# A change to a kernel

A Trainium2 kernel in raw Bass. Each change is traced through the code before it is run; then its result is given, and at the end why.

## The inputs

From the reference program:

~~~python
D_MODEL = 2048
BATCH = 1
SEQ = 256
DEPTH = 2
EPS = 1e-5
ROPE_THETA = 500000.0
BLOCK = 128
NEG_INF = -1e30
SWA_WINDOW = 128
A_Q_HEADS = 16
A_KV_HEADS = 4
A_HEAD_DIM = 64
A_Q_COLS = A_Q_HEADS * A_HEAD_DIM
A_KV_COLS = A_KV_HEADS * A_HEAD_DIM
B_WIDTH = 1024
CONV_WIDTH = 3
IN0_SPLITS = [A_Q_COLS, A_Q_COLS + A_KV_COLS, A_Q_COLS + 2 * A_KV_COLS,
              A_Q_COLS + 2 * A_KV_COLS + B_WIDTH, A_Q_COLS + 2 * A_KV_COLS + 2 * B_WIDTH]
IN0_COLS = A_Q_COLS + 2 * A_KV_COLS + 3 * B_WIDTH
MIX0_WIDTH = A_Q_COLS + B_WIDTH
C_Q_RANK = 512
C_HEADS = 16
C_HEAD_DIM = 128
IDX_HEADS = 16
IDX_HEAD_DIM = 64
INDEX_TOPK = 256
IN1_SPLITS = [C_Q_RANK, C_Q_RANK + C_HEAD_DIM, C_Q_RANK + 2 * C_HEAD_DIM,
              C_Q_RANK + 2 * C_HEAD_DIM + IDX_HEAD_DIM]
IN1_COLS = C_Q_RANK + 2 * C_HEAD_DIM + IDX_HEAD_DIM + IDX_HEADS
UQ_COLS = C_HEADS * C_HEAD_DIM + IDX_HEADS * IDX_HEAD_DIM
MIX1_WIDTH = C_HEADS * C_HEAD_DIM
PEER_HEADS = 8
PEER_N_KEYS = 128
def setup_inputs(seed: int = 0) -> dict:
    key = jax.random.key(seed)
    ks = jax.random.split(key, 24)
    f32 = jnp.float32
    def nrm(k, shape, scale):
        return jax.random.normal(k, shape, f32) * scale
    def gain(k, n):
        return 1.0 + 0.02 * jax.random.normal(k, (n,), f32)
    return {
        'x': jax.random.normal(ks[0], (BATCH, SEQ, D_MODEL), f32),
        'positions': jnp.broadcast_to(jnp.arange(SEQ, dtype=jnp.int32), (BATCH, SEQ)),
        'norm_mix0': gain(ks[1], D_MODEL),
        'w_in0': nrm(ks[2], (D_MODEL, IN0_COLS), D_MODEL ** -0.5),
        'sinks0': nrm(ks[3], (A_Q_HEADS,), 0.5),
        'conv_w0': nrm(ks[4], (CONV_WIDTH, B_WIDTH), CONV_WIDTH ** -0.5),
        'w_out0': nrm(ks[5], (MIX0_WIDTH, D_MODEL), MIX0_WIDTH ** -0.5),
        'norm_ffn0': gain(ks[6], D_MODEL),
        'peer_wq0': nrm(ks[7], (D_MODEL, PEER_HEADS * PEER_QDIM), D_MODEL ** -0.5),
        'peer_keys0': nrm(ks[8], (PEER_HEADS, 2, PEER_N_KEYS, PEER_HALF), PEER_HALF ** -0.5),
        'peer_u0': nrm(ks[9], (PEER_EXPERTS, D_MODEL), D_MODEL ** -0.5),
        'peer_v0': nrm(ks[10], (PEER_EXPERTS, D_MODEL), 0.25),
        'norm_mix1': gain(ks[11], D_MODEL),
        'w_in1': nrm(ks[12], (D_MODEL, IN1_COLS), D_MODEL ** -0.5),
        'g_qa1': gain(ks[13], C_Q_RANK),
        'w_uq1': nrm(ks[14], (C_Q_RANK, UQ_COLS), C_Q_RANK ** -0.5),
        'w_out1': nrm(ks[15], (MIX1_WIDTH, D_MODEL), MIX1_WIDTH ** -0.5),
        'norm_ffn1': gain(ks[16], D_MODEL),
        'peer_wq1': nrm(ks[17], (D_MODEL, PEER_HEADS * PEER_QDIM), D_MODEL ** -0.5),
        'peer_keys1': nrm(ks[18], (PEER_HEADS, 2, PEER_N_KEYS, PEER_HALF), PEER_HALF ** -0.5),
        'peer_u1': nrm(ks[19], (PEER_EXPERTS, D_MODEL), D_MODEL ** -0.5),
        'peer_v1': nrm(ks[20], (PEER_EXPERTS, D_MODEL), 0.25),
        'norm_final': gain(ks[21], D_MODEL),
    }
def setup_inputs(seed=0):
    import zlib
    import numpy as np
    out = dict(_drawn_inputs(seed))
    spreads = {}
    factors = {'sinks0': 3.546, 'g_qa1': 2.877, 'norm_ffn1': 3.737, 'norm_final': 2.76}
    for name, (base, spread) in spreads.items():
        noise = np.random.default_rng([zlib.crc32(name.encode()), seed]).standard_normal(out[name].shape)
        drawn = base * np.exp(spread * noise) if base else spread * noise
        out[name] = __import__('jax').numpy.asarray(drawn.astype(out[name].dtype))
    for name, factor in factors.items():
        out[name] = (out[name] * factor).astype(out[name].dtype)
    return out
~~~

## The kernel

This version passes the check below. Parts that the changes do not touch are left out, as marked.

~~~python
from contextlib import ExitStack
import numpy as np
import concourse.bass as bass
from concourse import mybir
P = 128
D = 2048
T = 256
NB = T // P
KT_ = D // P
CH = 512
EPS = 1e-5
NEG = -1e30
# ... lines 13 to 19 left out
HEADS = 16
PEER_H = 8
PEER_K = 16
NKEY = 128
SLOTS = PEER_H * PEER_K
RING = 8
WSLOTS = 4
TRANSPOSES = [("h0", 0, 8), ("qk0", 0, 6), ("keys0", 0, 4), ("h1", 0, 4), ("h1", 1, 4), ("q0", 1, 4)] + [
# ... lines 28 to 30 left out
    (name, b, *row) for b in (0, 1)
    for name, *row in (("in1", 8, 1, 2, 0), ("uq", 6, 2, 6, 0), ("out1", 16, 1, 0, 1), ("wq1", 16, 1, 4, 0))]
CONV_ORDER = (2, 3, 4, 5, 0, 1)
HALVES = 2 * len(CONV_ORDER)
# ... lines 35 to 41 stand in the diff
def ahead(table, name, b):
    return table[:[row[:2] for row in table].index((name, b))]
def tr_before(name, b=0):
    return sum(row[2] for row in ahead(TRANSPOSES, name, b))
# ... lines 46 to 57 left out
def shared_before(phase, n=0):
    return sum(SLOTS - j for p, j in SHARED.items() if p < phase) + (max(n - SHARED[phase], 0) if phase in SHARED else 0)
def norm_before(n):
    return sum(len(blocks) for _, blocks in NORMS[:n])
def program(nc, x, positions, norm_mix0, w_in0, sinks0, conv_w0, w_out0, norm_ffn0, peer_wq0,
# ... lines 63 to 70 left out
    AX = mybir.AxisListType
    ctx = ExitStack()
    with ctx:
        def sb(name, shape, dt=fp32):
            return ctx.enter_context(nc.sbuf_tensor(name, shape, dt))
        def sem(name):
            return ctx.enter_context(nc.semaphore(name))
        X = sb("X", [P, NB, D])
        H = sb("H", [P, NB, D])
        HT = sb("HT", [P, KT_, T])
        MT = sb("MT", [P, KT_, T])
        PR = sb("PR", [P, 9216])
        A = sb("A", [P, 4096])
# ... lines 84 to 87 left out
        KT = sb("KT", [P, 1024])
        ident = sb("ident", [P, P])
        band = sb("band", [P, T])
        keep = sb("keep", [P, T])
        VB = sb("VB", [P, NB, P])
# ... lines 93 to 95 left out
        sinks = sb("sinks", [P, HEADS])
# ... lines 97 to 104 left out
        soft = sb("soft", [P, 2, 6, 4])
        iw = sb("iw", [P, NB, HEADS])
        score = sb("score", [P, T])
        max8 = sb("max8", [P, 8])
        gsum = sb("gsum", [P, 2, PEER_H])
        gate = sb("gate", [P, NB, SLOTS])
        eidx = sb("eidx", [P, NB, SLOTS], u32)
        dots16 = sb("dots16", [P, PEER_K])
        dots = sb("dots", [P, SLOTS])
        wgt = sb("wgt", [P, SLOTS])
        ps = ctx.enter_context(nc.psum_tensor("ps", [P, 8 * 512], fp32))
        def flat(t):
            return t[:, :, :].rearrange("p a b -> p (a b)")
        Hf, MTf = flat(H), flat(MT)
        QKV = PR[:, 0:3072].rearrange("p (b n) -> p b n", b=NB)
        GATES = PR[:, 3072:9216].rearrange("p (g t) -> p g t", t=T)
# ... lines 121 to 131 left out
        MTB = MTf.rearrange("p (b k t) -> p b k t", b=NB, t=P)
        MT1 = MTB[:, 0, :, :]
        QT0 = Hf[:, 2048:4096].rearrange("p (k t) -> p k t", t=T)
        rope_tmp0 = Hf[:, 0:2048].rearrange("p (k n) -> p k n", k=4)
        rope_tmp1 = MTf[:, 1024:2048].rearrange("p (k n) -> p k n", k=4)
# ... lines 137 to 144 stand in the diff
        top_s, top_i = inA(0, 2 * PEER_H, PEER_K), inA(256, 2 * PEER_H, PEER_K).bitcast(u32)
        best_s, best_j = inA(512, PEER_H, PEER_K), inA(640, PEER_H, PEER_K).bitcast(u32)
        gelu = A[:, 1280:1280 + SLOTS]
        half_j, half_i = inA(768, 2, SLOTS).bitcast(u32), inA(1024, 2, SLOTS)
# ... lines 149 to 153 left out
        rows_l0 = [PR[:, 2048:4096], PR[:, 6144:8192], A[:, 2048:4096], HTf[:, 2048:4096]]
        rows_l1 = [PR[:, 4096:6144], PR[:, 6144:8192], A[:, 2048:4096], MTf[:, 2048:4096]]
        tiles_l0 = [small(t) for t in rows_l0]
        def bank(i, n=1, w=512):
            return ps[:, i * 512:(i + n - 1) * 512 + w]
        last_h, last_x = bank(0, 4), bank(4, 4)
        part = bank(4, 2)
        diag = [t[:, at + i * P:at + (i + 1) * P] for t, at in ((KT, 512), (A, 1408)) for i in range(DIAGS // 2)]
        def landings(phase, n):
            return 16 * ((phase * SLOTS + n) // RING + 1)
        x_loaded, gain_loaded, small_loaded = sem("x_loaded"), sem("gain_loaded"), sem("small_loaded")
        keys_loaded, out_stored = sem("keys_loaded"), sem("out_stored")
        w_loaded = [sem(f"w_loaded{i}") for i in range(WSLOTS)]
        w_used = sem("w_used")
        s_loaded = [sem(f"s_loaded{i}") for i in range(WSLOTS)]
        s_used = sem("s_used")
        keys1_loaded = sem("keys1_loaded")
        consts_ready = sem("consts_ready")
        conv_done = sem("conv_done")
        angles_ready, sines_ready = sem("angles_ready"), sem("sines_ready")
        sq_done, var_ready, root_ready, h_ready = (sem("sq_done"), sem("var_ready"),
                                                   sem("root_ready"), sem("h_ready"))
        cq_sq, cq_var, cq_root, cq_ready = sem("cq_sq"), sem("cq_var"), sem("cq_root"), sem("cq_ready")
        tr_done, tr_copied = sem("tr_done"), sem("tr_copied")
# ... lines 178 to 184 stand in the diff
                                                  sem("pv_copied"))
        rs_done, best_ready, gexp_done, routed = (sem("rs_done"), sem("best_ready"),
                                                  sem("gexp_done"), sem("routed"))
        part_read = sem("part_read")
        heads_routed = sem("heads_routed")
        landed = [sem(f"landed{i}") for i in range(RING)]
        ring_free = sem("ring_free")
        dots_saved, dots_ready, gelu_ready = sem("dots_saved"), sem("dots_ready"), sem("gelu_ready")
        lifted = sem("lifted")
        wgt_ready, diag_ready, pe_freed, merged = sem("wgt_ready"), sem("diag_ready"), sem("pe_freed"), sem("merged")
        vec_step, act_step, pool_step = sem("vec_step"), sem("act_step"), sem("pool_step")
# ... lines 196 to 198 left out
        def transposes(stage, b=0):
# ... lines 200 to 208 left out
            if stage in ("q0", "q1"):
# ... lines 210 to 223 left out
            kt = KT[:, 0:2 * T].rearrange("p (g t) -> p g t", g=2)
# ... lines 225 to 229 left out
        def _(sp):
# ... lines 231 to 233 left out
            sp.dma_start(X[:, 0, :], x[0, 0:P, :]).then_inc(x_loaded, 16)
            sp.dma_start(gain[:, :], gains[0].partition_broadcast(P)).then_inc(gain_loaded, 16)
            sp.dma_start(X[:, 1, :], x[0, P:T, :]).then_inc(x_loaded, 16)
# ... lines 237 to 318 left out
        def _(pool):
            steps = [0]
            def link(ins):
                steps[0] += 1
                ins.then_inc(pool_step, 1)
                pool.wait_ge(pool_step, steps[0])
# ... lines 325 to 332 left out
            nc.gpsimd.affine_select(out=band[:, P:T], in_=band[:, P:T], compare_op=ALU.is_ge, fill=NEG,
                                    base=0, pattern=[[-1, P]], channel_multiplier=1).then_inc(consts_ready, 1)
            bg, cg, hx = (GATES[:, 8 * i:8 * i + 8, :] for i in range(3))
            tmp = Hf[:, 0:2048].rearrange("p (g t) -> p g t", t=T)
            def tap(w):
                return conv_w[:, w, :].unsqueeze(2).broadcast_to([P, 8, T])
            pool.wait_ge(small_loaded, 64)
            pool.wait_ge(half_copied, 8)
            link(nc.gpsimd.tensor_tensor(cg, cg, hx, ALU.mult))
            nc.gpsimd.tensor_tensor(hx, cg, tap(2), ALU.mult)
            link(nc.gpsimd.tensor_tensor(tmp, cg, tap(1), ALU.mult))
            link(nc.gpsimd.tensor_tensor(hx[:, :, 1:T], hx[:, :, 1:T], tmp[:, :, 0:T - 1], ALU.add))
            link(nc.gpsimd.tensor_tensor(tmp, cg, tap(0), ALU.mult))
            link(nc.gpsimd.tensor_tensor(hx[:, :, 2:T], hx[:, :, 2:T], tmp[:, :, 0:T - 2], ALU.add))
            pool.wait_ge(half_copied, HALVES)
            hx, bg = (t.rearrange("p g (b t) -> p g b t", b=NB) for t in (hx, bg))
            nc.gpsimd.tensor_tensor(MTB[:, :, 8:16, :].rearrange("p b g t -> p g b t"), hx, bg,
                                    ALU.mult).then_inc(conv_done, 1)
# ... lines 351 to 353 left out
            def gather(layer, b, table, phase):
                for n in range(SLOTS):
                    if phase == 0 and n % PEER_K == 0:
                        pool.wait_ge(heads_routed, n // PEER_K + 1)
                    pool.wait_ge(ring_free, phase * SLOTS + n + 1)
                    at = phase * SLOTS + n - RING
                    if at >= 0 and shared_before(at // SLOTS, at % SLOTS + 1):
                        pool.wait_ge(pe_freed, shared_before(at // SLOTS, at % SLOTS + 1))
# ... lines 362 to 372 left out
        def _(act):
            steps = [0]
            def link(ins):
                steps[0] += 1
                ins.then_inc(act_step, 1)
                act.wait_ge(act_step, steps[0])
            def squares(n):
                for b in NORMS[n][1]:
                    nc.scalar.activation(H[:, b, :], X[:, b, :], ACT.Square,
# ... lines 382 to 385 left out
            def copy_transposes(stage, b=0):
                n0 = tr_before(stage, b)
                for n, (srcs, dst) in enumerate(transposes(stage, b)):
                    act.wait_ge(tr_done, n0 + n + 1)
                    nc.scalar.copy(dst, bank(n, w=len(srcs) * P).rearrange("p (g n) -> p g n", n=P)).then_inc(tr_copied, 1)
            def copy_queries(name):
                m0 = chunk_before(name)
                with act.Fori(0, 2) as i:
                    for c in range(2):
                        act.wait_ge(chunk_done, i * 2 + (m0 + c + 1))
                        src = bank(4 * ((m0 + c) % 2), 4).rearrange("p (g n) -> p g n", n=512)[:, :, 0:P]
                        nc.scalar.copy(PQT[:, bass.ds(i * 8 + c * 4, 4), :], src).then_inc(chunk_copied, 1)
            def copy_all_queries(layer, b):
                act.wait_ge(chunk_done, chunk_before(f"wq{layer}", b) + 1)
# ... lines 400 to 415 stand in the diff
                if layer == 1 or q >= 2:
                    act.wait_ge(pv_done, q - 1 + layer)
                src = bank(2, 2).rearrange("p (h n) -> p h n", h=4)[:, :, 0:nk * P]
                nc.scalar.copy(PT[layer][pr][:, :, 0:nk * P], src).then_inc(pt_copied, 1)
# ... lines 420 to 422 left out
                nc.scalar.copy(dst, bank(4 + pr, w=n * P).rearrange("p (h n) -> p h n", h=n)).then_inc(pv_copied, 1)
            def gate_exp(layer, b):
                act.wait_ge(best_ready, layer * NB + b + 1)
                nc.scalar.activation(gate[:, b, :], gate[:, b, :], ACT.Exp).then_inc(gexp_done, 1)
            def gelus(layer, b):
                act.wait_ge(dots_ready, layer * NB + b + 1)
                nc.scalar.activation(gelu[:, :], dots[:, :], ACT.Gelu).then_inc(gelu_ready, 1)
            def diagonals(phase, n0, n1):
                act.wait_ge(wgt_ready, (phase + 1) // 2)
                for n in range(n0, n1):
                    k = shared_before(phase, n)
                    if k >= DIAGS:
                        act.wait_ge(pe_freed, k - DIAGS + 1)
                    nc.scalar.activation(diag[k % DIAGS], ident[:, :], ACT.Identity,
                                         scale=wgt[:, n:n + 1]).then_inc(diag_ready, 1)
# ... lines 438 to 442 left out
            nc.scalar.activation(cosT[:, :, :], ang[:, :, :], ACT.Sin, scale=0.5).then_inc(sines_ready, 1)
            for c in range(3):
                act.wait_ge(chunk_done, c + 1)
                for b in range(NB):
                    last = nc.scalar.copy(QKV[:, b, c * CH:(c + 1) * CH], bank(4 * (c % 2) + b))
                last.then_inc(chunk_copied, 1)
            def copy_half(n):
                act.wait_ge(half_done, n + 1)
                g = 4 * CONV_ORDER[n // 2] + 2 * (n % 2)
                nc.scalar.copy(GATES[:, g:g + 2, :], bank(6 + n % 2).rearrange("p (g t) -> p g t", t=T)
# ... lines 453 to 463 left out
            for b in range(NB):
# ... lines 465 to 473 left out
                if b:
                    gelus(0, 0)
                    diagonals(1, SHARED[1], 88)
                gate_exp(0, b)
                if b:
                    diagonals(1, 88, SLOTS)
            for b in range(NB):
# ... lines 481 to 484 left out
                nc.scalar.copy(C1[:, 0:CH], bank(0)).then_inc(chunk_copied, 1)
                nc.scalar.copy(VB[:, b, :], bank(1)[:, P:2 * P])
                nc.scalar.copy(C1[:, CH:IN1_COLS], bank(1, w=IN1_COLS - CH)).then_inc(chunk_copied, 1)
                act.wait_ge(chunk_copied, copied_before("uq", b))
                nc.scalar.activation(A[:, 0:CH], C1[:, 0:CH], ACT.Square,
# ... lines 490 to 492 left out
                copy_transposes("cq", b)
                m0 = chunk_before("uq", b)
                for c in range(6):
                    if c in (0, 4):
# ... lines 497 to 502 stand in the diff
                gelus(b, 1 - b)
                copy_transposes("keys1", b)
                act.wait_ge(chunk_added, added_after("out1", b))
# ... lines 506 to 514 stand in the diff
            act.wait_ge(merged, 3)
            squares(7)
            for c in range(4):
                nc.scalar.copy(bank(4 + c), X[:, 1, c * CH:(c + 1) * CH]).then_inc(lifted, 1)
            gelus(1, 1)
            act.wait_ge(ring_free, RING + 8 * SLOTS)
# ... lines 521 to 524 left out
        def _(pe):
            def transpose_stage(stage, b=0):
                n0 = tr_before(stage, b)
                banks = transposes(stage, b)
                for n, (srcs, dst) in enumerate(banks):
                    for i, s in enumerate(srcs):
                        last = nc.tensor.transpose(ps[:, n * 512 + i * P:n * 512 + (i + 1) * P], s, ident[:, :])
# ... lines 532 to 536 left out
            def chunk_tile(m, tile, lhs, k0, count, width=CH, tokens=None):
                for k in range(tile.shape[1]):
                    kk = k0 + k
                    flags = dict(start=(kk == 0), stop=(kk == count - 1))
                    if tokens:
                        for g in range(4):
                            last = nc.tensor.matmul(bank(4 * (m % 2) + g, w=tokens), tile[:, k, g * P:(g + 1) * P],
                                                    lhs[:, kk, :], **flags)
                    else:
                        for b in range(lhs.shape[2] // P):
                            last = nc.tensor.matmul(bank(4 * (m % 2) + b, w=width), lhs[:, kk, b * P:(b + 1) * P],
                                                    tile[:, k, 0:width], **flags)
                return last
            def conv_half(n):
# ... lines 551 to 553 left out
                for g in (0, 1):
                    at = (6 + n % 2) * 512 + g * T
                    for t in range(2):
                        slot = (n0 + t) % WSLOTS
                        pe.wait_ge(w_loaded[slot], 16 * ((n0 + t) // WSLOTS + 1))
                        for k in range(8):
                            c = (n % 2 * 2 + g) * P
                            last = nc.tensor.matmul(ps[:, at:at + T], wtile(slot)[:, k, c:c + P], HT[:, 8 * t + k, :],
# ... lines 562 to 581 left out
            def whole_rows(name, b, rows, lhs, bank0=4):
                n = tiles_before(name, b)
                for k in range(KT_):
                    pe.wait_ge(s_loaded[n % WSLOTS], 16 * (n // WSLOTS + 1))
                    for c in range(4):
                        last = nc.tensor.matmul(bank(bank0 + c), lhs[:, k, :], rows[n % WSLOTS][:, c * CH:(c + 1) * CH],
# ... lines 588 to 591 left out
            def all_queries(layer, b, rows):
                whole_rows(f"wq{layer}", b, rows, HT1, 0)
                n0, c0 = tr_before(f"q{layer}", b), copied_before(f"wq{layer}", b)
                for n, (srcs, dst) in enumerate(transposes(f"q{layer}", b)):
                    pe.wait_ge(chunk_copied, c0 + n + 1)
                    for i, t in enumerate(srcs):
                        last = nc.tensor.transpose(ps[:, n * 512 + i * P:n * 512 + (i + 1) * P], t, ident[:, :])
                    last.then_inc(tr_done, 1)
                pe.wait_ge(tr_copied, n0 + 4)
# ... lines 601 to 607 stand in the diff
                    if layer == 0:
                        r = 64 * (h % 2)
                        lhs = QT0[r:r + 64, h // 2, b * P:(b + 1) * P]
# ... lines 611 to 617 stand in the diff
                pe.wait_ge(prob_ready, q + 1)
                if q >= 1:
                    pe.wait_ge(pt_copied, q)
                for i in range(4):
                    for kb in range(nk):
                        last = nc.tensor.transpose(ps[:, 1024 + i * T + kb * P:1024 + i * T + (kb + 1) * P],
                                                   SC[layer][pr][:, i, kb * P:(kb + 1) * P], ident[:, :])
                last.then_inc(pt_done, 1)
# ... lines 626 to 628 left out
                for i in range(4):
                    h = 4 * g + HEAD_OF_PLACE[layer][i]
                    for kb in range(nk):
                        if layer == 0:
                            r = 64 * (h % 2)
                            c = (4 + pr) * 512 + (h % 4 // 2) * P
                            o = ps[r:r + 64, c:c + P]
                            lhs = QKV[:, kb, 1280 + g * 64:1280 + (g + 1) * 64]
                        else:
                            o = ps[:, (4 + pr) * 512 + i * P:(4 + pr) * 512 + (i + 1) * P]
                            lhs = VB[:, kb, :]
                        last = nc.tensor.matmul(o, lhs, PT[layer][pr][:, i, kb * P:(kb + 1) * P],
                                                start=(kb == 0), stop=(kb == nk - 1))
                last.then_inc(pv_done, 1)
            def attention(layer, q0, n):
                scores(layer, q0)
                for q in range(q0, q0 + n):
                    if q + 1 < q0 + n:
# ... lines 647 to 651 left out
                pe.wait_ge(pv_copied, q0 + n)
            def weigh_part(phase):
                n0 = SHARED[phase]
                for n in range(n0, SLOTS):
# ... lines 656 to 658 left out
                    for c in range(2):
                        at = DVE_COLS + c * CH
                        last = nc.tensor.matmul(bank(4 + c), diag[k % DIAGS], ring[:, n % RING, at:at + CH],
                                                start=(n == n0), stop=(n == SLOTS - 1))
                    last.then_inc(pe_freed, 1)
            def key_scores(keys, count, phase):
                for g in range(2 * PEER_H):
                    last = nc.tensor.matmul(ps[:, g * NKEY:(g + 1) * NKEY], PQT[:, g, :], keys[:, g, :],
# ... lines 667 to 670 left out
            def queries_and_scores():
                n, m0, c0 = tiles_before("wq0", 0), chunk_before("wq0"), copied_before("wq0")
                for c in range(4):
# ... lines 674 to 681 left out
                    for g in range(4):
                        at = 2048 * ((m0 + c) % 2) + g * NKEY
                        last = nc.tensor.matmul(ps[:, at:at + NKEY], PQT[:, 4 * c + g, :], PKT0[:, 4 * c + g, :],
# ... lines 685 to 719 left out
            for b in range(NB):
# ... lines 721 to 723 left out
                for q in range(8):
                    pe.wait_ge(s_loaded[n % WSLOTS], 16 * (n // WSLOTS + 1))
                    for k in range(2):
                        for c, width in enumerate((CH, IN1_COLS - CH)):
                            at = k * IN1_COLS + c * CH
                            last = nc.tensor.matmul(bank(c, w=width), HT1[:, 2 * q + k, :],
# ... lines 730 to 738 left out
                for k in range(4):
                    pe.wait_ge(s_loaded[n % WSLOTS], 16 * (n // WSLOTS + 1))
                    for c in range(4):
                        last = nc.tensor.matmul(bank(c), MT1[:, k, :], rows_l1[n % WSLOTS][:, c * CH:(c + 1) * CH],
# ... lines 743 to 746 left out
                for q in range(2):
                    pe.wait_ge(s_loaded[n % WSLOTS], 16 * (n // WSLOTS + 1))
                    for k in range(2):
                        for c in range(2):
                            at = k * 1024 + c * CH
                            last = nc.tensor.matmul(bank(4 + c), MT1[:, 2 * q + k, :],
                                                    rows_l1[n % WSLOTS][:, at:at + CH],
                                                    start=(q == k == 0), stop=(q == k == 1))
                    last.then_inc(s_used, 1)
                    n += 1
                chunk_ends(s_used, WSLOTS + n)
# ... lines 758 to 763 stand in the diff
                    for i in range(4):
                        h = 4 * g + HEAD_OF_PLACE[0][i]
                        r = 64 * (h % 2)
                        at = (g % 2) * 1024 + i * T
# ... lines 768 to 773 stand in the diff
                pe.wait_ge(keys1_loaded, 16 * (b + 1))
                pe.wait_ge(chunk_added, added_after("out1", b))
                transpose_stage("keys1", b)
                pe.wait_ge(h_ready, norm_before(5 + 2 * b))
# ... lines 778 to 781 left out
        def _(dve):
            steps = [0]
            V = nc.vector
            def link(ins):
                steps[0] += 1
                ins.then_inc(vec_step, 1)
                dve.wait_ge(vec_step, steps[0])
            V.memset(max8[:, :], 0.0).then_inc(ring_free, RING)
            V.memset(wgt[:, :], 0.0).then_inc(chunk_added, 2)
            def inverse_root(bs, width, summed, n_sum, var, root, n):
                st = [stat[:, i, bs] for i in range(6)]
                dve.wait_ge(summed, n_sum)
                link(V.tensor_scalar(st[1], st[0], 1.0 / width, EPS, ALU.mult, ALU.add))
                V.reciprocal(st[2], st[1]).then_inc(var, 1)
                dve.wait_ge(root, n)
                link(V.tensor_tensor(st[4], st[3], st[3], ALU.mult))
                link(V.tensor_tensor(st[4], st[4], st[1], ALU.mult))
                link(V.tensor_scalar(st[4], st[4], -0.5, 1.5, ALU.mult, ALU.add))
                link(V.tensor_tensor(st[5], st[3], st[4], ALU.mult))
            def norm(n):
# ... lines 802 to 805 left out
                for b in blocks:
                    V.scalar_tensor_tensor(out=H[:, b, :], in0=last_x if n == 8 else X[:, b, :],
                                           scalar=stat[:, 5, b:b + 1],
                                           in1=gain[:, :], op0=ALU.mult, op1=ALU.mult).then_inc(h_ready, 1)
                dve.wait_ge(h_ready, norm_before(n + 1))
            def rope(v, cos, sin, tmp):
# ... lines 812 to 816 left out
                cs = cos[:, :, 0:HALF_ROT:step].unsqueeze(2).broadcast_to(shape)
                sn = sin[:, :, 0:HALF_ROT:step].unsqueeze(2).broadcast_to(shape)
                t = [tmp[:, i, 0:blocks * heads * half].rearrange("p (b h d) -> p b h d", b=blocks, h=heads)
                     for i in range(4)]
                V.tensor_tensor(t[0], a, cs, ALU.mult)
                V.tensor_tensor(t[1], b_, sn, ALU.mult)
                V.tensor_tensor(t[2], b_, cs, ALU.mult)
# ... lines 824 to 857 stand in the diff
                link(last)
                yield
                for g in range(groups):
                    last = V.max_index(idxs[:, g, 0:8], vals[:, g, 0:8], src[:, g, :])
                yield
                for g in range(groups):
                    last = V.match_replace(left[:, g, :], vals[:, g, 0:8], src[:, g, :], TAKEN)
# ... lines 865 to 869 left out
                yield
# ... lines 871 to 873 left out
                yield
# ... lines 875 to 877 left out
            def experts(b, h0, heads, s, rest, cand, spare, hot, first=False, read=None):
                hs, slots = slice(h0, h0 + heads), slice(h0 * PEER_K, (h0 + heads) * PEER_K)
                n = heads * PEER_K
                g0, G = 2 * h0, 2 * heads
                yield from top16(G, top_s[:, g0:g0 + G, :], top_i[:, g0:g0 + G, :], s, rest, read)
                yield
# ... lines 884 to 886 left out
                link(V.tensor_tensor(cand.rearrange("p (h a b) -> p h a b", a=PEER_K, b=PEER_K),
                                     ts[:, :, 0, :].unsqueeze(3).broadcast_to(grid),
                                     ts[:, :, 1, :].unsqueeze(2).broadcast_to(grid), ALU.add))
                yield from top16(heads, best_s[:, hs, :], best_j[:, hs, :], cand.rearrange("p (h n) -> p h n", h=heads),
                                 spare.rearrange("p (h n) -> p h n", h=heads))
                yield
                if h0 + heads == PEER_H:
                    gt = gate[:, b, :].rearrange("p (h k) -> p h k", k=PEER_K)
                    V.tensor_tensor(gt, best_s[:, :, :], best_s[:, :, 0:1].broadcast_to([P, PEER_H, PEER_K]),
                                    ALU.subtract).then_inc(best_ready, 1)
                bj = best_j[:, hs, :].rearrange("p h k -> p (h k)")
                V.tensor_single_scalar(half_j[:, 0, slots], bj, 4, ALU.logical_shift_right)
                link(V.tensor_single_scalar(half_j[:, 1, slots], bj, 15, ALU.bitwise_and))
                for c in range(2):
                    if c:
                        yield
                    link(V.tensor_tensor(hot.rearrange("p (s a) -> p s a", a=PEER_K),
                                         half_j[:, c, slots].unsqueeze(2).broadcast_to([P, n, PEER_K]),
                                         iota16[:, :].unsqueeze(1).broadcast_to([P, n, PEER_K]), ALU.is_equal))
                    link(V.tensor_tensor(spare.rearrange("p (h k a) -> p h k a", k=PEER_K, a=PEER_K),
                                         hot.rearrange("p (h k a) -> p h k a", k=PEER_K, a=PEER_K),
                                         ti[:, :, c, :].unsqueeze(2).broadcast_to(grid), ALU.mult))
                    link(V.reduce_sum(half_i[:, c, slots], spare.rearrange("p (s a) -> p s a", a=PEER_K), AX.X))
                last = V.scalar_tensor_tensor(out=eidx[:, b, slots], in0=half_i[:, 0, slots], scalar=float(NKEY),
                                              in1=half_i[:, 1, slots], op0=ALU.mult, op1=ALU.add)
# ... lines 912 to 915 left out
            def gates(layer, b):
                gt = gate[:, b, :].rearrange("p (h k) -> p h k", k=PEER_K)
                dve.wait_ge(gexp_done, layer * NB + b + 1)
                link(V.reduce_sum(gsum[:, 0, :], gt, AX.X))
                link(V.reciprocal(gsum[:, 1, :], gsum[:, 0, :]))
                V.tensor_tensor(gt, gt, gsum[:, 1, :].unsqueeze(2).broadcast_to([P, PEER_H, PEER_K]),
                                ALU.mult).then_inc(routed, 1)
# ... lines 923 to 949 left out
            def dot(b, phase, i, s, to):
                dve.wait_ge(ring_free, i * PEER_K + (phase * SLOTS + s + RING))
                dve.wait_ge(landed[s % RING], i * 32 + 16 * (phase * SLOTS // RING + s // RING + 1))
                V.tensor_tensor_reduce(out=junk, in0=ring[:, s % RING, :],
                                       in1=last_h if phase == 6 else H[:, b, :], scale=1.0, scalar=0.0,
                                       op0=ALU.mult, op1=ALU.add, accum_out=to).then_inc(ring_free, 1)
            def weigh(b, phase, i, s, weight):
                dve.wait_ge(ring_free, i * PEER_K + (phase * SLOTS + s + RING))
                dve.wait_ge(landed[s % RING], i * 32 + 16 * (phase * SLOTS // RING + s // RING + 1))
                cols = DVE_COLS if i * PEER_K + s >= SHARED.get(phase, SLOTS) else D
                acc = last_x if phase == 7 else X[:, b, 0:cols]
                V.scalar_tensor_tensor(out=acc, in0=ring[:, s % RING, 0:cols], scalar=weight, in1=acc,
                                       op0=ALU.mult, op1=ALU.add).then_inc(ring_free, 1)
            def expert_dots(layer, b, phase, between=None):
                o = layer * NB + b
                if between:
                    for n in range(SLOTS):
# ... lines 967 to 969 left out
                else:
                    with dve.Fori(0, PEER_H) as i:
# ... lines 972 to 976 left out
                        dve.wait_ge(ring_free, i * PEER_K + (phase * SLOTS + PEER_K + RING))
                        V.tensor_copy(dots[:, bass.ds(i * PEER_K, PEER_K)], dots16[:, :]).then_inc(dots_saved, 1)
                    dve.wait_ge(dots_saved, PEER_H + 1)
                dve.wait_ge(ring_free, (phase + 1) * SLOTS + RING)
                V.tensor_copy(wgt[:, 0:1], dots[:, 0:1]).then_inc(dots_ready, 1)
                dve.wait_ge(gelu_ready, o + 1)
                V.tensor_tensor(wgt[:, :], gelu[:, :], gate[:, b, :], ALU.mult).then_inc(wgt_ready, 1)
                dve.wait_ge(wgt_ready, o + 1)
            def expert_sum(b, phase, between=None):
                if between:
                    for n in range(SLOTS):
# ... lines 988 to 994 left out
                dve.wait_ge(ring_free, (phase + 1) * SLOTS + RING)
                if phase in SHARED:
                    dve.wait_ge(pe_freed, shared_before(phase, SLOTS))
                    cols = X[:, b, DVE_COLS:D]
                    V.tensor_tensor(cols, part, cols, ALU.add).then_inc(merged, 1)
# ... lines 1000 to 1004 left out
            V.tensor_copy(sinks[:, :].rearrange("p (g o e) -> p g o e", o=2, e=2),
                          sinks_in[:, :].rearrange("p (g e o) -> p g o e", o=2, e=2))
            for i in range(HALF_ROT):
                inv = float(np.float32(ROPE_THETA) ** np.float32(-i * 2.0 / (2 * HALF_ROT)))
                last = V.tensor_scalar(ang[:, :, i], pos_f[:, :], inv, None, ALU.mult)
# ... lines 1010 to 1013 left out
            c3 = float(np.float32(2 * np.pi - c1 - c2))
            link(V.tensor_scalar(turns[:, :, :], ang[:, :, :], float(1 / (2 * np.pi)), magic, ALU.mult, ALU.add))
            link(V.tensor_scalar(turns[:, :, :], turns[:, :, :], magic, None, ALU.subtract))
            for c in (c1, c2, c3):
                link(V.scalar_tensor_tensor(out=ang[:, :, :], in0=turns[:, :, :], scalar=-c, in1=ang[:, :, :],
                                            op0=ALU.mult, op1=ALU.add))
            V.tensor_scalar(ang[:, :, :], ang[:, :, :], 3.1415925, -3.1415925, ALU.min, ALU.max).then_inc(angles_ready, 1)
            dve.wait_ge(sines_ready, 1)
            link(V.tensor_tensor(cosT[:, :, :], cosT[:, :, :], cosT[:, :, :], ALU.mult))
            link(V.tensor_scalar(cosT[:, :, :], cosT[:, :, :], -2.0, 1.0, ALU.mult, ALU.add))
            dve.wait_ge(chunk_copied, 3)
            rope(QKV[:, :, 0:1280].rearrange("p b (h d) -> p b h d", d=64), cosT[:, :, :], sinT[:, :, :], rope_tmp0)
            kd = kdup[:, :].rearrange("p (b g n) -> p b g n", b=NB, g=4)
            for b in range(NB):
                for c in range(2):
                    last = V.tensor_copy(kd[:, b, :, c * 64:(c + 1) * 64],
# ... lines 1030 to 1040 stand in the diff
                    dve.wait_ge(chunk_done, i * 2 + (m0 + c + 1))
                    cols = X[:, 0, bass.ds(i * 1024 + c * CH, CH)]
                    V.tensor_tensor(cols, bank(4 * ((m0 + c) % 2)), cols, ALU.add).then_inc(chunk_added, 1)
            dve.wait_ge(chunk_added, added_before("out0") + 4)
# ... lines 1045 to 1061 stand in the diff
                inverse_root(slice(b, b + 1), Q_RANK, cq_sq, b + 1, cq_var, cq_root, b + 1)
                V.scalar_tensor_tensor(out=C1[:, 0:CH], in0=C1[:, 0:CH], scalar=stat[:, 5, b:b + 1],
                                       in1=gain_q[:, :], op0=ALU.mult, op1=ALU.mult).then_inc(cq_ready, 1)
                yield
# ... lines 1066 to 1070 left out
                yield
# ... lines 1072 to 1074 left out
                for c in range(2):
                    V.tensor_copy(ikdup[:, c * 64:(c + 1) * 64], C1[:, 768:832])
                V.tensor_scalar(iw[:, b, :].rearrange("p (g o e) -> p g o e", o=2, e=2),
                                C1[:, 832:848].rearrange("p (g e o) -> p g o e", o=2, e=2),
# ... lines 1079 to 1103 stand in the diff
                yield
                dve.wait_ge(chunk_added, added_after(f"out{layer}", b))
                norm(4 + 2 * b if layer else 2)
                yield
                yield from route(layer, b)
            def block_pieces(b):
                yield from mix_pieces(b)
                yield
                yield from out_pieces(1, b)
            def paced(pieces, at, finish=True):
                def between(place):
                    if place in at:
                        next(pieces, None)
                    if finish and place == SLOTS // 4 - 1:
# ... lines 1118 to 1125 stand in the diff
                yield from out_pieces(0, 1)
            pieces = first_pieces()
            expert_dots(0, 0, 0, paced(pieces, tuple(range(9)) + (11, 12), finish=False))
            expert_sum(0, 1, paced(pieces, range(0, 26, 2)))
            for b in range(NB):
                pieces = block_pieces(b)
                expert_dots(b, 1 - b, 2 + 2 * b, paced(pieces, MIX_AT, finish=False))
                expert_sum(1 - b, 3 + 2 * b, paced(pieces, OUT_AT))
# ... lines 1134 to 1142 left out
def kernel(**inputs):
# ... lines 1144 to 1151 left out
    args.append(nc.dram_tensor("out", (1, T, D), mybir.dt.float32, kind="ExternalOutput").ap())
# ... lines 1153 to 1155 left out
~~~

## The check

Each version is built for the chip and then run in the instruction-level simulator with its race detector on. The run must end, and the outputs must be finite and agree with the reference within bounds. A version can fail by a data race, a semaphore race, a deadlock, NaN or inf, wrong values, a read of memory that it has not written, or a refusal by the build. The simulator fills memory that was never written with NaN and refuses most reads of bytes that still belong to an earlier tile.

## Change 1, to the kernel above

~~~diff
--- before.py
+++ after.py
@@ -35,7 +35,7 @@
 CONV_BESIDE = [(2, 3), (4, 5), (6,), (7,), (8,), (9,), (10,), (11,)]
 NORMS = [(0, (0, 1)), (1, (0,)), (1, (1,)), (2, (0,)), (3, (0,)), (2, (1,)), (3, (1,)),
          (4, (0,)), (4, (1,))]
-SHARED = {1: 4, 3: 40, 5: 40}
+SHARED = {1: 4, 3: 24, 5: 24}
 DVE_COLS = 1024
 DIAGS = 8
 HEAD_OF_PLACE = [(0, 2, 1, 3), (0, 1, 2, 3)]
@@ -137,8 +137,7 @@
         SC = [[A[:, 0:1024], A[:, 1024:2048]], [A[:, 0:1024]] * 2]
         PT = [[A[:, 2048:3072], A[:, 3072:4096]], [A[:, 1024:2048]] * 2]
         SC, PT = ([[t.rearrange("p (h k) -> p h k", h=4) for t in pair] for pair in both] for both in (SC, PT))
-        IXL = A[:, 0:1024].rearrange("p (h k) -> p h k", h=4)
-        ixsum = A[:, 1024:1024 + T]
+        IXL = [t.rearrange("p (h k) -> p h k", h=4) for t in (A[:, 0:1024], MTf[:, 1024:2048])]
         junk = kdup[:, :].bitcast(bf16)
         def inA(at, groups, n):
             return A[:, at:at + groups * n].rearrange("p (g n) -> p g n", n=n)
@@ -178,7 +177,8 @@
         chunk_done, chunk_copied, chunk_added = sem("chunk_done"), sem("chunk_copied"), sem("chunk_added")
         half_done, half_copied = sem("half_done"), sem("half_copied")
         roped = sem("roped")
-        ix_done, ix_read = sem("ix_done"), sem("ix_read")
+        ix_done, ix_read, ix_weights, ix_summed = sem("ix_done"), sem("ix_read"), sem("ix_weights"), sem("ix_summed")
+        keep_ready, den_ready = sem("keep_ready"), sem("den_ready")
         sc_done, sc_read, exp_done, prob_ready = (sem("sc_done"), sem("sc_read"), sem("exp_done"),
                                                   sem("prob_ready"))
         pt_done, pt_copied, pv_done, pv_copied = (sem("pt_done"), sem("pt_copied"), sem("pv_done"),
@@ -400,16 +400,37 @@
                 for c in range(4):
                     nc.scalar.copy(Q1[:, c * CH:(c + 1) * CH], bank(c)).then_inc(chunk_copied, 1)
                 copy_transposes(f"q{layer}", b)
+            def relu_index(b):
+                n = (b + 1) * P
+                for g in range(4):
+                    act.wait_ge(ix_done, 4 * b + g + 1)
+                    if g >= 2:
+                        act.wait_ge(ix_summed, 4 * b + g - 1)
+                    src = bank(2 * (g % 2), 2).rearrange("p (h k) -> p h k", h=4)[:, :, 0:n]
+                    nc.scalar.activation(IXL[g % 2][:, :, 0:n], src, ACT.Relu).then_inc(ix_read, 1)
+                    for i in range(4):
+                        last = nc.scalar.activation(diag[4 * (g % 2) + i], ident[:, :], ACT.Identity,
+                                                    scale=iw[:, b, 4 * g + i:4 * g + i + 1])
+                    last.then_inc(ix_weights, 1)
             def exps(layer, q):
                 act.wait_ge(sc_read, q + 1)
                 pr, nk = q % 2, (q % 8) // 4 + 1
                 s = SC[layer][pr]
+                if layer:
+                    act.wait_ge(pt_done, q)
                 for h in range(4):
-                    last = nc.scalar.activation(s[:, h, 0:nk * P], s[:, h, 0:nk * P], ACT.Exp,
+                    src = ps[:, h * T:h * T + nk * P] if layer else s[:, h, 0:nk * P]
+                    last = nc.scalar.activation(s[:, h, 0:nk * P], src, ACT.Exp, scale=float(P) ** -0.5 if layer else 1.0,
                                                 bias=soft[:, pr, 0, h:h + 1], accum_out=soft[:, pr, 1, h:h + 1])
                 if layer == 0:
                     last = nc.scalar.activation(soft[:, pr, 3, :], soft[:, pr, 2, :], ACT.Exp)
                 last.then_inc(exp_done, 1)
+                if layer:
+                    act.wait_ge(den_ready, q - 7)
+                    for h in range(4):
+                        last = nc.scalar.activation(s[:, h, 0:nk * P], s[:, h, 0:nk * P], ACT.Identity,
+                                                    scale=soft[:, pr, 5, h:h + 1])
+                    last.then_inc(prob_ready, 1)
             def copy_out(layer, q):
                 pr, b, g, nk = q % 2, (q % 8) // 4, q % 4, (q % 8) // 4 + 1
                 act.wait_ge(pt_done, q + 1)
@@ -497,6 +518,7 @@
                         act.wait_ge(chunk_done, m0 + 1 + c // 4)
                     nc.scalar.copy(UQ[:, c * CH:(c + 1) * CH], bank(c)).then_inc(chunk_copied, 1)
                 copy_transposes("qk1", b)
+                relu_index(b)
                 for q in range(8 + 4 * b, 12 + 4 * b):
                     exps(1, q)
                     copy_out(1, q)
@@ -506,9 +528,9 @@
                 squares(4 + 2 * b)
                 copy_transposes("h3", b)
                 copy_all_queries(1, b)
-                diagonals(3 + 2 * b, SHARED[3 + 2 * b], 104)
+                diagonals(3 + 2 * b, SHARED[3 + 2 * b], 100)
                 gate_exp(1, b)
-                diagonals(3 + 2 * b, 104, SLOTS)
+                diagonals(3 + 2 * b, 100, SLOTS)
             act.wait_ge(routed, 4)
             for c in range(4):
                 nc.scalar.copy(bank(c), H[:, 1, c * CH:(c + 1) * CH]).then_inc(lifted, 1)
@@ -601,7 +623,7 @@
             def scores(layer, q):
                 pr, b, g, nk = q % 2, (q % 8) // 4, q % 4, (q % 8) // 4 + 1
                 if q % 8:
-                    pe.wait_ge(sc_read, q)
+                    pe.wait_ge(exp_done if layer else sc_read, q)
                 for i in range(4):
                     h = 4 * g + HEAD_OF_PLACE[layer][i]
                     o = ps[:, i * T:i * T + nk * P]
@@ -611,7 +633,10 @@
                         rhs = KT[r:r + 64, g * T:g * T + nk * P]
                     else:
                         lhs, rhs = QT1[:, h, :], KT[:, 0:nk * P]
-                    last = nc.tensor.matmul(o, lhs, rhs, start=True, stop=True)
+                    last = nc.tensor.matmul(o, lhs, rhs, start=True, stop=layer == 0)
+                    if layer:
+                        pe.wait_ge(keep_ready, b + 1)
+                        last = nc.tensor.matmul(o, ident[:, :], keep[:, 0:nk * P], start=False, stop=True)
                 last.then_inc(sc_done, 1)
             def values(layer, q):
                 pr, b, g, nk = q % 2, (q % 8) // 4, q % 4, (q % 8) // 4 + 1
@@ -758,6 +783,13 @@
                 pe.wait_ge(chunk_copied, done + 6)
                 pe.wait_ge(roped, 2 + b)
                 transpose_stage("qk1", b)
+                def sum_index(g):
+                    pe.wait_ge(ix_weights, 4 * b + g + 1)
+                    for i in range(4):
+                        last = nc.tensor.matmul(bank(4, w=(b + 1) * P), diag[4 * (g % 2) + i],
+                                                IXL[g % 2][:, i, 0:(b + 1) * P],
+                                                start=(g == i == 0), stop=(g == i == 3))
+                    last.then_inc(ix_summed, 1)
                 for g in range(4):
                     if g >= 2:
                         pe.wait_ge(ix_read, 4 * b + g - 1)
@@ -768,6 +800,9 @@
                         last = nc.tensor.matmul(ps[:, at:at + (b + 1) * P], IQT[r:r + 64, h // 2, :],
                                                 KT[r:r + 64, T:T + (b + 1) * P], start=True, stop=True)
                     last.then_inc(ix_done, 1)
+                    if g:
+                        sum_index(g - 1)
+                sum_index(3)
                 pe.wait_ge(ix_read, 4 * b + 4)
                 attention(1, 8 + 4 * b, 4)
                 whole_rows("out1", b, rows_l1, MT1)
@@ -824,34 +859,41 @@
                 link(V.tensor_tensor(t[3], a, sn, ALU.mult))
                 V.tensor_tensor(a, t[0], t[1], ALU.subtract)
                 link(V.tensor_tensor(b_, t[2], t[3], ALU.add))
-            def mask_scores(layer, q):
+            def mask_scores(q):
                 pr, g, nk = q % 2, q % 4, (q % 8) // 4 + 1
                 dve.wait_ge(sc_done, q + 1)
-                if layer == 1 or q >= 2:
-                    dve.wait_ge(pt_done, q - 1 + layer)
-                    dve.wait_ge(prob_ready, q - 1 + layer)
+                if q >= 2:
+                    dve.wait_ge(pt_done, q - 1)
+                    dve.wait_ge(prob_ready, q - 1)
                 src = ps[:, 0:1024].rearrange("p (h k) -> p h k", h=4)[:, :, 0:nk * P]
-                mask = (band[:, T - nk * P:T], keep[:, 0:nk * P])[layer]
-                s = SC[layer][pr][:, :, 0:nk * P]
-                link(V.scalar_tensor_tensor(out=s, in0=src, scalar=float((64, P)[layer]) ** -0.5,
-                                            in1=mask.unsqueeze(1).broadcast_to([P, 4, nk * P]),
+                s = SC[0][pr][:, :, 0:nk * P]
+                link(V.scalar_tensor_tensor(out=s, in0=src, scalar=64.0 ** -0.5,
+                                            in1=band[:, T - nk * P:T].unsqueeze(1).broadcast_to([P, 4, nk * P]),
                                             op0=ALU.mult, op1=ALU.add))
                 link(V.reduce_max(soft[:, pr, 4, :], s, AX.X))
-                if layer == 0:
-                    hs = sinks[:, 4 * g:4 * g + 4]
-                    link(V.tensor_tensor(soft[:, pr, 4, :], soft[:, pr, 4, :], hs, ALU.max))
-                    V.tensor_tensor(soft[:, pr, 2, :], hs, soft[:, pr, 4, :], ALU.subtract)
+                hs = sinks[:, 4 * g:4 * g + 4]
+                link(V.tensor_tensor(soft[:, pr, 4, :], soft[:, pr, 4, :], hs, ALU.max))
+                V.tensor_tensor(soft[:, pr, 2, :], hs, soft[:, pr, 4, :], ALU.subtract)
                 V.tensor_scalar(soft[:, pr, 0, :], soft[:, pr, 4, :], -1.0, None, ALU.mult).then_inc(sc_read, 1)
-            def normalise(layer, q):
+            def normalise(q):
                 pr, nk = q % 2, (q % 8) // 4 + 1
                 dve.wait_ge(exp_done, q + 1)
                 den = soft[:, pr, 1, :]
-                if layer == 0:
-                    link(V.tensor_tensor(den, den, soft[:, pr, 3, :], ALU.add))
+                link(V.tensor_tensor(den, den, soft[:, pr, 3, :], ALU.add))
                 link(V.reciprocal(soft[:, pr, 5, :], den))
-                s = SC[layer][pr][:, :, 0:nk * P]
+                s = SC[0][pr][:, :, 0:nk * P]
                 V.tensor_tensor(s, s, soft[:, pr, 5, :].unsqueeze(2).broadcast_to([P, 4, nk * P]),
                                 ALU.mult).then_inc(prob_ready, 1)
+            def largest(q):
+                pr, nk = q % 2, (q % 8) // 4 + 1
+                dve.wait_ge(sc_done, q + 1)
+                dve.wait_ge(prob_ready, q - 1)
+                src = ps[:, 0:1024].rearrange("p (h k) -> p h k", h=4)[:, :, 0:nk * P]
+                link(V.reduce_max(soft[:, pr, 4, :], src, AX.X))
+                V.tensor_scalar(soft[:, pr, 0, :], soft[:, pr, 4, :], -float(P) ** -0.5, None, ALU.mult).then_inc(sc_read, 1)
+            def denominators(q):
+                dve.wait_ge(exp_done, q + 1)
+                V.reciprocal(soft[:, q % 2, 5, :], soft[:, q % 2, 1, :]).then_inc(den_ready, 1)
             def top16(groups, vals, idxs, src, left, read=None):
                 for g in range(groups):
                     last = V.max(vals[:, g, 0:8], src[:, g, :])
@@ -1030,11 +1072,11 @@
                                          QKV[:, b, 1024:1280].rearrange("p (g d) -> p g d", g=4))
             last.then_inc(roped, 1)
             dve.wait_ge(consts_ready, 1)
-            mask_scores(0, 0)
+            mask_scores(0)
             for q in range(8):
                 if q < 7:
-                    mask_scores(0, q + 1)
-                normalise(0, q)
+                    mask_scores(q + 1)
+                normalise(q)
             m0 = chunk_before("out0")
             with dve.Fori(0, 2) as i:
                 for c in range(2):
@@ -1045,17 +1087,6 @@
             norm(1)
             for _ in first_route(0):
                 pass
-            def index_group(b, g):
-                n = (b + 1) * P
-                dve.wait_ge(ix_done, 4 * b + g + 1)
-                src = ps[:, (g % 2) * 1024:(g % 2 + 1) * 1024].rearrange("p (h k) -> p h k", h=4)[:, :, 0:n]
-                V.scalar_tensor_tensor(out=IXL[:, :, 0:n], in0=src, scalar=0.0,
-                                       in1=iw[:, b, 4 * g:4 * g + 4].unsqueeze(2).broadcast_to([P, 4, n]),
-                                       op0=ALU.max, op1=ALU.mult).then_inc(ix_read, 1)
-                dve.wait_ge(ix_read, 4 * b + g + 1)
-                link(V.reduce_sum((ixsum if g else score)[:, 0:n], IXL[:, :, 0:n].rearrange("p h k -> p k h"), AX.X))
-                if g:
-                    link(V.tensor_tensor(score[:, 0:n], score[:, 0:n], ixsum[:, 0:n], ALU.add))
             def mix_pieces(b):
                 norm(3 + 2 * b)
                 yield
@@ -1079,25 +1110,26 @@
                                 float(HEADS) ** -0.5 * 64.0 ** -0.5, None, ALU.mult).then_inc(roped, 1)
                 dve.wait_ge(roped, 2 + b)
                 yield
-                for g in range(4):
-                    index_group(b, g)
-                    if g == 1:
-                        yield
-                yield
                 n = (b + 1) * P
-                link(V.tensor_tensor(score[:, n - P:n], score[:, n - P:n], band[:, P:T], ALU.add))
+                dve.wait_ge(ix_summed, 4 * b + 4)
+                if b:
+                    V.tensor_copy(score[:, 0:P], bank(4, w=P))
+                link(V.tensor_tensor(score[:, n - P:n], bank(4, w=n)[:, n - P:n], band[:, P:T], ALU.add))
                 for r in range(TOPK_KEYS // 8):
                     link(V.max(max8[:, :], score[:, 0:n]))
                     link(V.match_replace(score[:, 0:n], max8[:, :], score[:, 0:n], TAKEN))
                     if r == 3:
                         yield
                 link(V.tensor_scalar(keep[:, 0:n], score[:, 0:n], TAKEN / 2, NEG, ALU.is_gt, ALU.mult))
-                link(V.tensor_tensor(keep[:, n - P:n], keep[:, n - P:n], band[:, P:T], ALU.add))
-                for q in range(8 + 4 * b, 12 + 4 * b):
+                V.tensor_tensor(keep[:, n - P:n], keep[:, n - P:n], band[:, P:T], ALU.add).then_inc(keep_ready, 1)
+                yield
+                q0 = 8 + 4 * b
+                largest(q0)
+                for q in range(q0, q0 + 4):
                     yield
-                    mask_scores(1, q)
-                    yield
-                    normalise(1, q)
+                    denominators(q)
+                    if q < q0 + 3:
+                        largest(q + 1)
             def out_pieces(layer, b):
                 dve.wait_ge(chunk_done, chunk_before(f"out{layer}", b) + 1)
                 V.tensor_tensor(X[:, b, :], bank(4, 4), X[:, b, :], ALU.add).then_inc(chunk_added, 1)
@@ -1118,8 +1150,8 @@
                         for _ in pieces:
                             pass
                 return between
-            MIX_AT = (0, 4, 7, 8) + tuple(range(10, 22)) + (30,)
-            OUT_AT = (0, 9, 10, 12, 13, 15, 16, 18, 19, 21, 22, 24, 25, 27)
+            MIX_AT = (0, 4, 7, 8, 11, 12, 13, 14, 15, 16, 17, 25, 27)
+            OUT_AT = (5, 6, 8, 9, 11, 12, 14, 16, 18, 20, 22, 24, 26)
             def first_pieces():
                 for c in range(1, 4):
                     yield from first_route(c)
~~~

### Trace

1. Hunks in order.
 - `SHARED` for phases 3 and 5 falls from 40 to 24.
 - `IXL` becomes two buffers, A[0:1024] and MTf[1024:2048]. `ixsum` goes.
 - New semaphores: `ix_weights`, `ix_summed`, `keep_ready`, `den_ready`.
 - ACT gains `relu_index` (banks 0-3 to IXL, eight diagonals). Layer-1 `exps` now reads banks 0-1 and scales the probabilities.
 - ACT's `diagonals` split moves from 104 to 100.
 - PE `scores` waits on `exp_done` in layer 1 and adds `keep` through `ident`.
 - PE gains `sum_index` into bank 4.
 - DVE: `mask_scores` and `normalise` become layer 0 only. `largest` and `denominators` serve layer 1. `index_group` goes, and `mix_pieces` has different yields.
 - `MIX_AT` falls from 17 to 13 entries, `OUT_AT` from 14 to 13.

2. Index handshake, b=0.
 - PE does groups 0 and 1 (`ix_done` 2), then `sum_index(0)` waits `ix_weights` 1. ACT needs only `ix_done` 1 for that.
 - Group 2 on PE waits `ix_read` 1. ACT's g=2 waits `ix_summed` 1, given by `sum_index(0)`. Group 3 waits `ix_read` 2 and ACT `ix_summed` 2.
 - b=1 adds 4 throughout. No cycle.
 - IXL[g%2] and diag[4*(g%2)+i] are reused only after `ix_summed` of g-2. `iw` reaches ACT through `roped`, PE and `ix_done`.
 - The increment sits on the fourth diagonal. The Trainium skill (PSUM) gives ScalarE a strict FIFO queue, so the earlier relu write is covered.

3. Is the sum in bank 4 sound? The start flag is only at g=i=0, and the matmuls between go to banks 0-3. The skill's PSUM page limits a first matmul's clearing to its own bank, so the partial sum survives. DVE reads bank 4 after `ix_summed` 4b+4. PE writes values there only after `keep_ready`. Closed.

4. Does IXL[1] meet `rope_tmp1`, also MTf[1024:2048]? The rope ends before `roped`, which precedes `ix_done`. MT1 writes there come after the sums. The placement of `IQT` is in lines left out. Diagonals 4-7 at A[1408:1920] overlap PT[1], but PT is written after `pt_done`, which follows every sum on PE. Closed as far as printed.

5. Masked scores. For each i, `start=True, stop=False` is followed at once by the `keep` matmul with `start=False`. Head i+1 in the same bank starts only after head i is complete. ident.T @ keep gives keep, and -1e30 times 128**-0.5 still makes exp zero. The bias is minus the maximum times the same scale. Correct.

6. Attention counts, q=8: `largest(8)` needs `prob_ready` 7 and gives `sc_read` 9. `exps` needs `pt_done` 8 and gives `exp_done` 9. `denominators(8)` gives `den_ready` 1, matching q-7. ACT gives `prob_ready` 9. At q=12, `den_ready` 5 follows four earlier increments. `prob_ready` moves from DVE to ACT between 8 and 9, ordered by `den_ready`. Reuse of soft[:, pr, 5, :] is covered by `largest`'s wait on `prob_ready` q-1. No cycle.

7. Pacing: which pieces run inside `expert_dots`? ACT's printed order in block b is `relu_index(b)`, the four `exps`/`copy_out`, `gelus(b, 1 - b)`, `copy_transposes("keys1", b)`, a wait on `chunk_added`, then `squares(4 + 2 * b)`. `gelus` waits for `dots_ready`, which DVE gives only after all 128 dots and every piece placed among them. All of attention must therefore run within `MIX_AT`, and nothing needing `squares(4 + 2 * b)` may.

8. Segments of the new `mix_pieces`, by printed yields: norm (1), cq norm (2), two rope parts (3, 4), sum and the first top-k rounds (5), remaining rounds and `keep_ready` (6), `largest(q0)` (7), then one per q (8 to 11). `block_pieces` yields after the 11th. The 12th `next` runs the X addition of `out_pieces` and stops at its yield. The 13th runs `dve.wait_ge(chunk_added, ...)` and `norm(4 + 2 * b)`. `MIX_AT` has 4 + 7 + 2 = 13 entries, so that norm falls at place 27, inside `expert_dots`.

9. Could an unprinted yield (lines 1066-1070, 1072-1074) shift this by one?
 - Old count: printed yields give 16 segments. The old places are four, then range(10, 22), which is twelve, then 30. The sixteen fit exactly, leaving 30 for the X addition.
 - New count: four, then 11 to 17, which is seven, fit the eleven exactly. 25 and 27 are left over.
 - `first_pieces` supports it: nine places, then (11, 12) for addition and norm, then 13 places in the sum, suggesting 13 route segments. The new `OUT_AT` has 13, leaving no place for a norm. The old one had 14, with a lone 0 for the norm and a gap until 9 for the queries.
 - One hidden yield would make the 13th `next` the addition, which is harmless. The printed counts speak against it but cannot exclude it.

10. Consequence at b=0, phase 2. At place 27 DVE enters `norm(4)`. Its opening lines are left out, but `inverse_root` begins with `dve.wait_ge(summed, n_sum)`, whose sum comes from ACT's `squares(4)`. ACT stands in `gelus(0, 1)` on `dots_ready` 2. DVE gives that only after dots 108 to 127, behind the norm. DVE waits for ACT and ACT for DVE. Before the change the norm was the first piece of the expert sum, after `gelu_ready`.

11. Remaining: split at 100. ACT blocks in `gate_exp` after diagonal 99. Pool's ring then lets DVE reach about slot 107, place 26. `best_ready` comes a few pieces before the last `OUT_AT` place, 26, so it arrives in time. With `SHARED` 24, `shared_before(3)` is still 124 and later counts follow the table. Closed.

12. The handshakes, accumulation and masks hold. The fault met first is the thirteenth piece: `norm(4)` within the dots needs squares that ACT issues only after the gelu of those same dots. It holds on every schedule if the yields are as printed. The residual doubt is one hidden yield. The forecast is a hang in phase 2.

Verdict before the run: it deadlocks (chance of passing: 27 in 100).

### Result

The version deadlocked.

~~~text
DeadlockException: Deadlock detected!
simulate(): machine quiescent with 23 timeline(s) still parked — deadlock:
  core 0 I-12517: parked on SemWait { wait: SyncWait { sync_type: semaphore, id: 120, ant_name: Some("sq_done"), wait_mode: sem_ge_imm, wait_value: Some(6), wait_reg: None }, receive_overhead_ns: 7 }
  core 0 I-2273: parked on SemWait { wait: SyncWait { sync_type: semaphore, id: 164, ant_name: Some("ring_free"), wait_mode: sem_ge_imm, wait_value: Some(377), wait_reg: None }, receive_overhead_ns: 8 }
  core 0 I-360: parked on SemWait { wait: SyncWait { sync_type: semaphore, id: 114, ant_name: Some("s_used"), wait_mode: sem_ge_imm, wait_value: Some(83), wait_reg: None }, receive_overhead_ns: 0 }
  core 0 I-6132: parked on SemWait { wait: SyncWait { sync_type: semaphore, id: 166, ant_name: Some("dots_ready"), wait_mode: sem_ge_imm, wait_value: Some(2), wait_reg: None }, receive_overhead_ns: 8 }
[cut]
~~~

## Trying a fix

Step 10 found it. DVE parks on `sq_done` 6, which is `norm(4)` by `NORMS`; ACT parks on `dots_ready` 2 in `gelus(0, 1)`. Pool's `ring_free` 377 leaves 112 dots done, place 27. The norm needs a place in `OUT_AT` instead, as for both blocks before.

~~~diff
--- before.py
+++ after.py
@@ -1151,6 +1151,6 @@
                             pass
                 return between
-            MIX_AT = (0, 4, 7, 8, 11, 12, 13, 14, 15, 16, 17, 25, 27)
-            OUT_AT = (5, 6, 8, 9, 11, 12, 14, 16, 18, 20, 22, 24, 26)
+            MIX_AT = (0, 4, 7, 8, 11, 12, 13, 14, 15, 16, 17, 25)
+            OUT_AT = (0, 5, 6, 8, 9, 11, 12, 14, 16, 18, 20, 22, 24, 26)
             def first_pieces():
                 for c in range(1, 4):
~~~

Twelve places end the dots with the addition at 25, so `dots_ready` and the gelu come before the norm at place 0 of the sum. The other thirteen places keep their route pieces, so `best_ready` should still come by place 26, before the ring blocks at the split of 100. The risk is a race or a wrong value in the new index and attention code that the hang hid, since layer 1's later phases have not yet run. The printed handshakes look closed. Chance of passing: 84 in 100.

The patched version passed the check.

The run confirms that the norm's place was the fault, and that the later phases which the hang hid also run clean; a chip did not run it. The patch cures the cycle without a new wait. It puts `norm(4 + 2 * b)` back where it ran before the change, and keeps the new index and attention code. Issuing `squares(4 + 2 * b)` ahead of `gelus(b, 1 - b)` on ACT might be another mend; it would rest on left-out lines. That `best_ready` comes by place 26 rested on left-out lines.

## Why change 1 failed

The rule comes from the code: two in-order engines must not each wait for what the other issues later. Before the change, the norm was the first piece of `expert_sum`, behind `gelu_ready`, so ACT had already left `gelus` and could issue `squares(4 + 2 * b)`. A chip would hang as well (not run).

The trace in hindsight. The verdict was right. Steps 8 to 10 decided it. Step 10 has one false number: "dots 108 to 127, behind the norm". The parked `ring_free` wait puts dots 0 to 111 before the norm and 112 to 127 behind it. Step 9 left a doubt about unprinted yields, and the `sq_done` wait settles it: none shifted the norm out of the dots. Step 10's reading of the norm's opening wait is confirmed too. Step 11's ring argument is not shown by the failing run, only consistent with the pass of the patched version.

To carry over. When a change alters a generator of interleaved pieces or its placement tuple, recount the pieces against the places. For each piece that moves into an earlier loop, check that the engine feeding it does not first wait for the end of that loop.
